# A change to a kernel

A Trainium2 kernel in raw Bass. Each change is traced through the code before it is run; then its result is given, and at the end why.

## The inputs

From the reference program:

~~~python
D_MODEL = 1024
BATCH = 1
SEQ = 512
DEPTH = 1
HEAD_DIM = 64
FOX_HEADS = 8
SB_HEADS = 4
POOL_GROUPS = 4
POOL_WINDOWS = (2, 4, 8, 16)
POOL_GROUP_DIM = 64
FOX_W = FOX_HEADS * HEAD_DIM
SB_W = SB_HEADS * HEAD_DIM
POOL_W = POOL_GROUPS * POOL_GROUP_DIM
D_MIX = FOX_W + POOL_W + SB_W
Q_BLOCK = 128
EPS = 1e-6
NEG = -1e30
IN_SPLITS = (
    FOX_W, FOX_W, FOX_W, FOX_W,
    FOX_HEADS,
    POOL_W, POOL_W,
    SB_W, SB_W, SB_W, SB_W,
)
D_IN = sum(IN_SPLITS)
DEPTH_2 = 2
N_A_LAYERS = DEPTH_2 // 2
N_B_LAYERS = DEPTH_2 - N_A_LAYERS
M_HEADS = 4
M_DV = D_MODEL // M_HEADS
M_DK = M_DV // 2
M_CHUNK = 64
GATE_CAP = 15.0
M_QK_W = M_HEADS * M_DK
M_V_W = M_HEADS * M_DV
M_IN_COLS = 2 * M_QK_W + 2 * M_V_W + 2 * M_HEADS
M_SPLITS = [M_QK_W, 2 * M_QK_W, 2 * M_QK_W + M_V_W, 2 * M_QK_W + 2 * M_V_W, 2 * M_QK_W + 2 * M_V_W + M_HEADS]
A_HEAD_DIM = 64
A_Q_HEADS = D_MODEL // A_HEAD_DIM
A_KV_HEADS = 4
A_GROUP = A_Q_HEADS // A_KV_HEADS
WINDOW = 128
PLE_DIM = 256
def setup_inputs(seed=0):
    out = dict(first_inputs(seed))
    for name, value in second_inputs(seed + 1).items():
        if name != "x":
            out[name + "_2"] = value
    return out
def setup_inputs(seed=0):
    import zlib
    import numpy as np
    out = dict(_drawn_inputs(seed))
    spreads = {}
    factors = {'norm_g': 4.388,
     'q_norm_g': 31.036,
     'k_norm_g': 26.308,
     'pool_scale': 22.882,
     'a_b_igate_2': 200.0,
     'a_head_norm_g_2': 200.0,
     'kv_b_2': 8.0,
     'b_b_q_2': 47.857,
     'b_sinks_2': 8.0,
     'b_b_o_2': 4.247,
     'ple_b_gate_2': 8.0,
     'a_b_fgate_2': 8.0}
    for name, (base, spread) in spreads.items():
        noise = np.random.default_rng([zlib.crc32(name.encode()), seed]).standard_normal(out[name].shape)
        drawn = base * np.exp(spread * noise) if base else spread * noise
        out[name] = __import__('jax').numpy.asarray(drawn.astype(out[name].dtype))
    for name, factor in factors.items():
        out[name] = (out[name] * factor).astype(out[name].dtype)
    return out
~~~

## The kernel

This version passes the check below. Parts that the changes do not touch are left out, as marked.

~~~python
from contextlib import ExitStack
import numpy as np
import concourse.bass as bass
from concourse import mybir
F32 = mybir.dt.float32
F32R = mybir.dt.float32r
I32 = mybir.dt.int32
BF16 = mybir.dt.bfloat16
ACT = mybir.ActivationFunctionType
ALU = mybir.AluOpType
P = 128
T = 512
NT = T // P
D = 1024
KD = D // P
# ... lines 16 to 19 left out
M_HEADS, M_DK, M_DV = 4, 128, 256
# ... lines 21 to 28 left out
RAW_SLOTS, W_SLOTS = 2, 4
X_PARTS = 4
WOVEN = 3
ACC = 4
PACKED_AT = {0: 0, 1: T, 3: T + 3 * P, 2: 2 * T}
# ... lines 34 to 45 left out
        self.first, self.tiles, self.per_tile, self.reader = first, tiles, per_tile, reader
        self.blocks = int(tiles * per_tile)
        self.last = first + self.blocks
        self.act_before, self.dve_before = act_before, dve_before
        self.before = act_before if reader == "act" else dve_before
# ... lines 51 to 59 left out
def constant_columns():
# ... lines 61 to 90 left out
    at, cols = {}, []
    for name, a in parts.items():
        a = np.asarray(a, np.float32)
        at[name] = (sum(x.shape[1] for x in cols), a.shape[1])
        cols.append(a)
    return at, np.ascontiguousarray(np.concatenate(cols, 1))
CONST_AT, CONSTANTS = constant_columns()
# ... lines 98 to 102 left out
PARAM_AT = {}
# ... lines 104 to 123 left out
def build(nc, x, weights, constants, params, positions, ple_in, out):
    with ExitStack() as ctx:
        def sb(name, shape, dt=F32, where=ctx):
            return where.enter_context(nc.sbuf_tensor(name, shape, dt))
        def sem(name):
            return ctx.enter_context(nc.semaphore(name))
        X = sb("X", [P, KD, T])
        A_hi = sb("A_hi", [P, KD, T], F32R)
        A_lo = sb("A_lo", [P, KD, T], F32R)
        W_raw = sb("W_raw", [P, RAW_SLOTS, KD * P])
        W_hi = sb("W_hi", [P, W_SLOTS, KD * P], F32R)
        W_lo = sb("W_lo", [P, W_SLOTS, KD * P], F32R)
        CONST = sb("CONST", [P, CONSTANTS.shape[1]])
# ... lines 137 to 143 stand in the diff
        GK = sb("GK", [P, 1])
        EPS_COL = sb("EPS_COL", [P, 2])
        HOLD, HOLD_ACT = sb("HOLD", [1, 1 + W_SLOTS]), sb("HOLD_ACT", [1, 20])
        IDENT_B, FOX_MASK_B = sb("IDENT_B", [P, P], BF16), sb("FOX_MASK_B", [P, P], BF16)
        BEFORE_B, PAST_B = sb("BEFORE_B", [P, P], BF16), sb("PAST_B", [P, P], BF16)
        BAND_MASK_B, ONE_B = sb("BAND_MASK_B", [P, 2 * P], BF16), sb("ONE_B", [3, P], BF16)
        with ExitStack() as part:
            QK = sb("QK", [P, 8, T], F32, part)
            SBQ, SBK = sb("SBQ", [P, SB_HEADS, T], F32, part), sb("SBK", [P, 2, T], F32, part)
# ... lines 153 to 171 left out
            with ExitStack() as sub:
                ATT = sb("ATT", [P, 2, PACKED], F32, sub)
                SP_T = sb("SP_T", [P, 2, PACKED], F32, sub)
        with ExitStack() as part:
            MQK = sb("MQK", [P, 8, T], F32, part)
# ... lines 177 to 182 left out
            with ExitStack() as sub:
                MG = sb("MG", [36, 3, T], F32, sub)
                ROWS = sb("ROWS", [M_HEADS, 4, T], F32, sub)
# ... lines 186 to 202 left out
        PS = ctx.enter_context(nc.psum_tensor("PS", [P, 8, T], F32))
        def const(name, width=None, row=slice(None), skip=0):
            at, full = CONST_AT[name]
            return CONST[row, at + skip:at + skip + (width or full)]
        def param(name, i=0, rows=slice(None)):
            at = PARAM_AT[name][0]
            return PARAM[rows, at + i:at + i + 1]
        x_in = [sem(f"x_in{part}") for part in range(X_PARTS)]
        c_in, c_rest, p_in, pos_in, ple_got, out_done = (sem(n) for n in (
            "c_in", "c_rest", "p_in", "pos_in", "ple_got", "out_done"))
# ... lines 213 to 215 left out
        sums_read = {"act": sem("sums_read_act"), "dve": sem("sums_read_dve")}
        by_act, by_dve = sums_read["act"], sums_read["dve"]
        a_hi, a_lo = sem("a_hi"), sem("a_lo")
        h_sq, h_hi, h_lo = sem("h_sq"), sem("h_hi"), sem("h_lo")
        p_hi, p_lo = sem("p_hi"), sem("p_lo")
# ... lines 221 to 227 stand in the diff
        v_ready = sem("v_ready")
        zeroed, hold_set = sem("zeroed"), sem("hold_set")
        stage_zeroed = sem("stage_zeroed")
        mix_ready = sem("mix_ready")
        gated = sem("gated")
# ... lines 233 to 243 left out
        m_spread, m_dec, m_scored, m_w, m_weighed, m_den_read, m_var, m_sd, m_normed, m_turned = (
            sem("m_" + n) for n in ("spread", "dec", "scored", "w", "weighed", "den_read", "var", "sd", "normed", "turned"))
# ... lines 246 to 266 left out
        def sink_at(p, h):
            at = PARAM_AT["sinks"][0]
# ... lines 269 to 275 left out
        def packed(buffer, slot, j=None, skip=0, width=None):
            if j is None:
                return buffer[:, slot, :]
            at = PACKED_AT[j] + skip
# ... lines 280 to 288 left out
        class Own:
# ... lines 290 to 295 left out
            def wait(self):
                n = self.n
                if self.loop is not None:
                    n = self.start + (self.n - self.start) + self.loop * self.per
                self.eng.wait_ge(self.s, n)
# ... lines 301 to 326 left out
        def _(pool):
            def split(n, s, use):
                r = s % RAW_SLOTS
                pool.wait_ge(w_in[r], 16 * (use + 1))
                if not early(n, W_SLOTS):
                    pool.wait_ge(block_done, n - W_SLOTS + 1)
                pool.tensor_tensor(HOLD[:, 1 + s:2 + s], HOLD[:, 0:1], HOLD[:, 0:1], ALU.add)
                pool.tensor_scalar(W_hi[:, s, :], W_raw[:, r, :], 1.0, 1.0, ALU.mult, ALU.mult).then_inc(w_hi, 1)
                pool.wait_ge(w_hi, n + 1)
                pool.tensor_tensor(W_lo[:, s, :], W_raw[:, r, :], W_hi[:, s, :].bitcast(F32),
                                   ALU.subtract).then_inc(w_lo, 1)
            pool.memset(HOLD[:], 0.0).then_inc(hold_set, 1)
            pool.wait_ge(hold_set, 1)
            uses = W_SLOTS // RAW_SLOTS
            for n in range(W_SLOTS):
                split(n, n, n // RAW_SLOTS)
            with pool.Fori(1, N_BLOCKS // W_SLOTS) as g:
                for s in range(W_SLOTS):
                    split(g * W_SLOTS + s, s, g * uses + s // RAW_SLOTS)
            for n in range(N_BLOCKS // W_SLOTS * W_SLOTS, N_BLOCKS):
                split(n, n % W_SLOTS, n // RAW_SLOTS)
        @block.tensor
        def _(pe):
            def product(phase, hi, lo, ready, ready_at, beside=None, woven=False,
                        between=None):
                ph = PLAN[phase]
                per = max(1, int(ph.per_tile))
                pe.wait_ge(by_act, ph.act_before)
                if ph.dve_before:
# ... lines 356 to 362 stand in the diff
                            if k == 0:
# ... lines 364 to 369 stand in the diff
                        if between and k == 0:
                            between()
                def tile(i, j):
                    if woven and early(i, WOVEN):
# ... lines 374 to 378 left out
                    bank = j % ACC
                    if not early(i, ACC):
                        pe.wait_ge(sums_read[ph.reader], ph.before + i - ACC + 1)
                    for b in range(per):
                        slot = (ph.first + j * per + b) % W_SLOTS
                        pe.wait_ge(w_lo, i * per + (ph.first + b + 1))
                        for k in range(KD):
                            kk = b * KD + k
                            if early(i, 1):
                                pe.wait_ge(ready, ready_at + kk + 1)
                            w = slice(k * P, k * P + P)
                            first, last = kk == 0, kk == per * KD - 1
                            pe.matmul(PS[:, bank, :], W_hi[:, slot, w], hi[:, kk, :], start=first, stop=False)
                            pe.matmul(PS[:, bank, :], W_lo[:, slot, w], hi[:, kk, :], start=False, stop=False)
                            done = pe.matmul(PS[:, bank, :], W_hi[:, slot, w], lo[:, kk, :], start=False, stop=last)
# ... lines 394 to 396 left out
                grouped(pe, ph.tiles, tile, ACC)
# ... lines 398 to 401 left out
            def turn_values(phase, at):
                ph = PLAN[phase]
                def turn(i):
                    pe.wait_ge(by_act, ph.before + i + 1)
                    if i >= 2:
                        pe.wait_ge(v_ready, at + i - 1)
                    for t in range(NT):
                        mm = pe.transpose(PS[:, beside_bank(i), t * P:t * P + P], SQ[:, i % 2, t * P:t * P + P],
                                          const("ident"))
                    mm.then_inc(turned, 1)
                return turn
            def angles():
                pe.wait_ge(pos_float, 1)
                pe.matmul(PS[:, 6, :], const("one", row=slice(0, 1)), POS_F[:], start=True, stop=True).then_inc(pos_wide, 1)
            def norm_columns(source, at):
                for t in range(NT):
                    mm = pe.matmul(PS[:, 5, at + t:at + t + 1], source[:, t * P:t * P + P], const("mean", 1), start=True,
# ... lines 419 to 426 stand in the diff
                norm_columns(SQSUM, NT).then_inc(stats_done, 1)
                spread_rstd(0)
            def head_norm(i):
                if i == 0:
                    pe.wait_ge(c_rest, 16)
                pe.wait_ge(qk_sq, i + 1)
                if i >= 2:
                    pe.wait_ge(qk_sd, i - 1)
                pe.matmul(PS[:, beside_bank(i), :], const("head_mean"), SQ[:, i % 2, :], start=True,
                          stop=True).then_inc(qk_ms, 1)
            def softmax_attention(S, keys, stage, values, mask, log_gates=None):
                PR_, PT_, O_, Q_ = stage
                def turn_outputs(p):
                    pe.wait_ge(S.o_read, p * 2 + 2)
                    for t in range(NT):
                        mm = pe.transpose(PS[:, 2, t * P:t * P + P], O_[:, t, :], const("ident"))
                    mm.then_inc(S.pair_turned, 1)
                def pair(p, k_tile, next_k=None, first=False, last=None):
                    def u(n):
                        return p * 8 + n
                    def scores(pair_, n, k_tile):
                        h, i = n // NT, n % NT
                        first, width = keys(i)
                        bank = 3 + n % 3
# ... lines 451 to 460 left out
                        mm = pe.matmul(PS[:, bank, width - mw:width], IDENT_B[:], mask[:, mask.shape[1] - mw:], start=False,
                                       stop=True)
                        mm.then_inc(S.scored, 1)
                    def transposes(n):
                        first, width = keys(n % NT)
# ... lines 466 to 468 left out
                        for j in range(width // P):
                            mm = pe.transpose(PS[:, 6 + n % 2, j * P:j * P + P], PR_[:, n % 2, j * P:j * P + P],
                                              const("ident"))
                        mm.then_inc(S.turned, 1)
                    def weigh(n):
# ... lines 474 to 478 left out
                        for j in range(width // P):
                            mm = pe.matmul(PS[:, h, i * P:i * P + P], PT_[:, n % 2, j * P:j * P + P],
# ... lines 481 to 500 left out
            def pool_product():
                for c in range(2):
                    pe.wait_ge(pooled, c + 1)
                    at = PARAM_AT["w_pool"][0] + c * P
                    pe.matmul(PS[:, 6 + c, :], PARAM[:, at:at + P], POOLED[:, c, :], start=True,
                              stop=True).then_inc(pool_done, 1)
            def stick_scores(h):
# ... lines 508 to 511 left out
                for j in range(NT):
                    mm = pe.matmul(packed_scores(h, j), SBK[:, h // 2, j * P:j * P + P], SBQ[:, h, j * P:T],
                                   start=j != 3, stop=True, skip_group_check=True)
                mm.then_inc(sb_scored, 1)
            def stick_breaking():
                def sums(h, tiles=range(NT)):
                    pe.wait_ge(sb_sp, NT * (h + 1))
                    for j in tiles:
# ... lines 520 to 524 left out
                        mm = pe.matmul(packed_scores(h, j)[:, 0:P], IDENT_B[:], BEFORE_B[:], start=False, stop=True,
# ... lines 526 to 528 left out
                def gate(i):
                    ph = PLAN["late1"]
                    slot = (ph.first + i) % W_SLOTS
# ... lines 532 to 540 left out
                def weigh(h):
                    c, half = h // 2, slice(h % 2 * HD, h % 2 * HD + HD)
                    pe.wait_ge(sb_att, h + 1)
                    for j in range(NT):
                        mm = pe.matmul(PS[half, 6 + c, j * P:T], V1[:, j, 4 + c, half], packed(ATT, h % 2, j),
# ... lines 546 to 564 left out
            def memory_columns():
                pe.wait_ge(v_ready, 14)
                pe.wait_ge(m_rows, 1)
                for t in range(NT):
                    for r in range(2):
                        mm = pe.transpose(PS[:, 6, (t * 2 + r) * M_HEADS:(t * 2 + r + 1) * M_HEADS],
                                          ROWS[:, r * 3, t * P:t * P + P], const("ident", M_HEADS, slice(0, M_HEADS)))
                mm.then_inc(m_cols_turned, 1)
            def spread_maxima(h):
# ... lines 574 to 578 left out
                for bank in (plain, plain + 1):
                    mm = pe.matmul(PS[:, bank, :], const("select", P, slice(0, M_HEADS), h * P), ROWS[:, 2, :],
                                   start=True, stop=True)
                for t in range(NT):
                    mm = pe.matmul(PS[:, plain + 1, t * P:t * P + P], IDENT_B[:], PAST_B[:], start=False,
                                   stop=True, skip_group_check=True)
                mm.then_inc(m_spread, 1)
            def matrix_memory():
                def scores(h):
                    if h:
                        pe.wait_ge(m_w, h)
                    for j in range(NT):
                        mm = pe.matmul(packed_scores(1, j), MQK[:, 2 * h + 1, j * P:j * P + P], MQK[:, 2 * h, j * P:T],
                                       start=j != 3, stop=True, skip_group_check=True)
                    mm.then_inc(m_scored, 1)
                def weigh(h):
# ... lines 595 to 599 left out
                    for i in range(NT):
                        for j in range(i + 1):
                            weights = packed(DEC, h, j, (i - j) * P, P)
                            pe.matmul(memory_out(h, i), weights, V2[:, j, h, 0:M_DV], start=j == 0, stop=j == i)
                            mm = pe.matmul(PS[:, 3, i:i + 1], weights, V2[:, j, h, M_DV:M_DV + 1], start=j == 0,
                                           stop=j == i)
                    mm.then_inc(m_weighed, 1)
# ... lines 607 to 613 left out
            def turn_memory(f):
                h, c = f // 2, f % 2
                pe.wait_ge(m_normed, NT * (3 if f in (3, 4) else h + 1))
                if f == 5:
                    pe.wait_ge(m_den_read, M_HEADS)
                for t in range(NT):
# ... lines 620 to 632 stand in the diff
                product(phase, A_hi, A_lo, a_lo, KD * A_STAGE[stage], beside=beside, woven=woven,
                        between=between)
            def project(l, i):
                ph = PLAN[f"proj{l}"]
                n, quarter = ph.first + i // 4, i % 4
                if i == 0:
# ... lines 639 to 645 stand in the diff
                    slot = n % W_SLOTS
                    pe.matmul(PS[:, i % ACC, :], W_hi[:, slot, w], P_hi[:, k, :], start=k == 0, stop=False)
                    pe.matmul(PS[:, i % ACC, :], W_lo[:, slot, w], P_hi[:, k, :], start=False, stop=False)
                    mm = pe.matmul(PS[:, i % ACC, :], W_hi[:, slot, w], P_lo[:, k, :], start=False, stop=k == 1)
                mm.then_inc(block_done if quarter == 3 else proj_part, 1)
            def mlp(l):
# ... lines 652 to 659 stand in the diff
                ph = PLAN["rope3"]
                pe.wait_ge(by_act, ph.before + i + 1)
                if i >= 2:
                    pe.wait_ge(roped, i - 1)
                pe.matmul(PS[:, beside_bank(i), :], const("rope"), RAWQ[:, i % 2, :], start=True,
# ... lines 665 to 722 left out
        def _(act):
            own = Own(act, act_own)
            held, tables = [0], [8]
            def sums(phase, step):
                ph = PLAN[phase]
                def tile(i, j):
                    act.wait_ge(block_done, (i + 1) * int(ph.per_tile) + ph.first)
                    step(i, PS[:, j % ACC, :], ph.before + i)
                grouped(act, ph.tiles, tile, ACC)
            def split(source, k, stage, ready, at):
                act.wait_ge(ready, at)
                act.activation(A_hi[:, k, :], source, ACT.Copy).then_inc(a_hi, 1)
            def hold():
                at = held[0] = held[0] % 8 + 1
                act.activation(HOLD_ACT[:, at:at + 1], HOLD_ACT[:, 0:1], ACT.Copy)
            def load_table(func):
                at = tables[0] = tables[0] + 1
                act.activation(HOLD_ACT[:, at:at + 1], HOLD_ACT[:, 0:1], func)
            def log_one_plus_exp(dst, src):
                own(act.activation(dst, src, ACT.Abs))
                own.wait()
                own(act.activation(dst, dst, ACT.Exp, scale=-1.0))
                own.wait()
                return act.activation(dst, dst, ACT.Ln, bias=1.0)
# ... lines 747 to 751 left out
            def first_norm():
                act.wait_ge(zeroed, 1)
                load_table(ACT.Sqrt)
                for k in range(KD):
                    if k % (KD // X_PARTS) == 0:
                        act.wait_ge(x_in[k // (KD // X_PARTS)], 16)
                    if k >= 2:
                        act.wait_ge(sq_added, k - 1)
                    act.activation(SQ[:, k % 2, :], X[:, k, :], ACT.Square).then_inc(sq_ready, 1)
                act.wait_ge(stats_done, 1)
                act.activation(SMALL[:, 48:52], PS[:, 5, NT:2 * NT], ACT.Sqrt, bias=EPS_COL[:, 0:1]).then_inc(sd_ready, 1)
                for k in range(KD):
                    split(MIX[:, k % 2, :], k, 0, mix_ready, k + 1)
            def fox_gates(i, bank, at):
                act.activation(FF[:, 0, :], bank[0:FOX_HEADS], ACT.Identity, bias=param("b_f", 0, slice(0, FOX_HEADS))).then_inc(by_act, 1)
                act.wait_ge(by_act, at + 1)
                log_one_plus_exp(FF[:, 1, :], FF[:, 0, :]).then_inc(fox_soft, 1)
            def head_sd(i):
                act.wait_ge(qk_ms, i + 1)
                if i >= 2:
                    act.wait_ge(qk_normed, i - 1)
                act.activation(MIX[:, i % 2, :], PS[:, 4 + i % 2, :], ACT.Sqrt, bias=EPS_COL[:, 0:1]).then_inc(qk_sd, 1)
            def fox_qk(i, bank, at):
                act.activation(QK[:, i, :], bank, ACT.Copy).then_inc(by_act, 1)
                act.wait_ge(by_act, at + 1)
                if i >= 2:
                    act.wait_ge(qk_ms, i - 1)
                act.activation(SQ[:, i % 2, :], QK[:, i, :], ACT.Square).then_inc(qk_sq, 1)
                if i:
                    head_sd(i - 1)
            def sb_pool(i, bank, at):
                if i < 2:
                    act.activation(SBQ[0:HD, 2 * i, :], bank[0:HD], ACT.Copy, scale=QK_SCALE)
                    act.activation(SBQ[HD:P, 2 * i + 1, :], bank[HD:P], ACT.Copy, scale=QK_SCALE).then_inc(by_act, 1)
                elif i < 4:
                    act.activation(SBK[:, i - 2, :], bank, ACT.Copy).then_inc(by_act, 1)
                else:
                    act.activation(PX[:, i - 4, PAD:], bank, ACT.Copy).then_inc(by_act, 1)
            def values(at_v, bias=False):
                def step(i, bank, at):
                    if i >= 2:
                        act.wait_ge(turned, at_v + i - 1)
                    if bias:
                        act.activation(SQ[:, i % 2, :], bank, ACT.Identity, bias=param("b_v", i)).then_inc(by_act, 1)
                    else:
                        act.activation(SQ[:, i % 2, :], bank, ACT.Copy).then_inc(by_act, 1)
# ... lines 798 to 803 left out
            def softmax_attention(S, keys, stage, mixed_at=None, sinks=False):
                PR_, PT_, Q_ = stage
# ... lines 806 to 886 left out
            def memory_gates(i, bank, at):
                act.activation(MG[:, 0, :], bank[0:36], ACT.Identity, bias=param("b_gates", 0, slice(0, 36))).then_inc(by_act, 1)
                act.wait_ge(by_act, at + 1)
                act.activation(MG[:, 1, :], MG[:, 0, :], ACT.Tanh, scale=1.0 / CAP).then_inc(m_tanh, 1)
# ... lines 891 to 895 left out
            def memory_columns():
# ... lines 897 to 899 left out
                act.activation(MCOL[:, :, 1, :], cols[:, :, 1, :], ACT.Exp, scale=-1.0).then_inc(m_cols, 1)
                act.wait_ge(m_cols, 1)
            def decays():
                for h in range(M_HEADS):
                    act.wait_ge(m_spread, h + 1)
                    plain = spread_bank(h)
                    for j in range(NT):
                        u = MCOL[:, j, 0, h:h + 1]
                        if j + 1 < NT:
                            act.activation(packed(DEC, h, j, P), PS[:, plain, (j + 1) * P:T], ACT.Exp, bias=u)
                        last = act.activation(packed(DEC, h, j, 0, P), PS[:, plain + 1, j * P:j * P + P], ACT.Exp, bias=u)
                    last.then_inc(m_dec, 1)
            def matrix_memory():
                load_table(ACT.Sqrt)
                for h in range(M_HEADS):
                    act.wait_ge(m_var, h + 1)
                    act.activation(SMALL[:, 12 + 4 * h:16 + 4 * h], SMALL[:, 12 + 4 * h:16 + 4 * h], ACT.Sqrt,
                                   bias=EPS_COL[:, 1:2]).then_inc(m_sd, 1)
                for f in range(KD):
                    split(MIX[:, f % 2, :], f, 3, mix_ready, 16 + f + 1)
            def squares(phase, n):
                ph = PLAN[phase]
# ... lines 922 to 938 stand in the diff
                    base = HALF_FF * (2 * l + half)
                    def hidden(i, bank, at):
                        slot = (i if isinstance(i, int) else at_j[0]) % 2
                        if not early(i, 2):
                            act.wait_ge(h_sq, i + (base - 1))
                        act.activation(RELU[:, slot, :], bank, ACT.Relu).then_inc(by_act, 1)
                        act.wait_ge(h_sq, i + (base + 1))
                        hold()
                        act.activation(H_hi[:, i, :], SQR[:, slot, :], ACT.Copy).then_inc(h_hi, 1)
                    ph = PLAN[f"up{l}{letter}"]
                    at_j = [0]
                    def tile(i, j):
                        at_j[0] = j
                        act.wait_ge(block_done, i + (ph.first + 1))
                        hidden(i, PS[:, j, :], None)
                    grouped(act, ph.tiles, tile, ACC)
# ... lines 955 to 960 left out
            def embed(l):
                ph = PLAN[f"proj{l}"]
                def projected(i):
                    if i % 4 == 3:
                        act.wait_ge(block_done, ph.first + i // 4 + 1)
                    else:
                        act.wait_ge(proj_part, 6 * l + i // 4 * 3 + i % 4 + 1)
                    act.activation(PROJ[:, i, :], PS[:, i % ACC, :], ACT.Copy).then_inc(by_act, 1)
# ... lines 969 to 1040 left out
        def _(dve):
# ... lines 1042 to 1045 left out
            def prepare():
# ... lines 1047 to 1052 left out
                dve.memset(EPS_COL[:, 0:1], EPS).then_inc(zeroed, 1)
                dve.wait_ge(zeroed, 1)
            def angles():
# ... lines 1056 to 1061 left out
                own.wait()
                own(dve.tensor_scalar(TURN[:], ANG[:], 1.0 / two_pi, magic, ALU.mult, ALU.add))
                own.wait()
                own(dve.tensor_scalar(TURN[:], TURN[:], magic, None, ALU.subtract))
                own.wait()
                for c in (c1, c2, c3):
                    own(dve.scalar_tensor_tensor(out=ANG[:], in0=TURN[:], scalar=-c, in1=ANG[:], op0=ALU.mult, op1=ALU.add))
                    own.wait()
                top = float(np.nextafter(np.float32(np.pi), np.float32(0)))
                own(dve.tensor_scalar(ANG[:], ANG[:], top, -top, ALU.min, ALU.max))
                own.wait()
                own(dve.tensor_scalar(ROT_TMP[:], ANG[:], float(np.pi / 2), -two_pi, ALU.is_gt, ALU.mult))
                own.wait()
                dve.scalar_tensor_tensor(out=TURN[:], in0=ANG[:], scalar=float(np.pi / 2), in1=ROT_TMP[:], op0=ALU.add,
                                         op1=ALU.add).then_inc(angle_ready, 1)
                dve.wait_ge(angle_ready, 1)
                dve.tensor_scalar(TURN[:], TURN[:], top, -top, ALU.min, ALU.max).then_inc(angle_ready, 1)
            def add_square(i, n_before):
                dve.wait_ge(sq_ready, n_before + i + 1)
                if i:
                    dve.wait_ge(sq_added, n_before + i)
                dve.tensor_tensor(SQSUM[:], SQSUM[:], SQ[:, i % 2, :], ALU.add).then_inc(sq_added, 1)
# ... lines 1084 to 1104 stand in the diff
                    dve.scalar_tensor_tensor(out=MIX[:, k % 2, :], in0=X[:, k, :], scalar=param("norm_g", k), in1=PS[:, 6, :],
                                             op0=ALU.mult, op1=ALU.mult).then_inc(mix_ready, 1)
                    if k:
                        low_part(k - 1, 0, MIX[:, (k - 1) % 2, :])
                low_part(KD - 1, 0, MIX[:, (KD - 1) % 2, :])
            def running_sum(out, rows_in):
                n = out.shape[0]
                return dve.tensor_tensor_scan(out, MEAN[0:n, :], rows_in, 0.0, ALU.mult, ALU.add)
            def fox_gates():
                dve.wait_ge(fox_soft, 1)
                own(dve.scalar_tensor_tensor(out=FF[:, 2, :], in0=FF[:, 0, :], scalar=0.0, in1=FF[:, 1, :], op0=ALU.min,
                                             op1=ALU.subtract))
                own.wait()
                own(running_sum(FF[:, 1, :], FF[:, 2, :]))
                own.wait()
                own(dve.tensor_scalar(FF[:, 0, :], FF[:, 1, :], -1.0, None, ALU.mult))
                own.wait()
                for part in range(3):
                    dve.tensor_copy(FF_PART[:, part, :], FF[:, 0, :]).then_inc(fox_rows, 1)
                    if part < 2:
                        dve.wait_ge(fox_rows, part + 1)
                        own(dve.tensor_tensor(FF[:, 0, :], FF[:, 0, :], FF_PART[:, part, :], ALU.subtract))
                        own.wait()
            def fox_qk():
                for i in range(8):
                    dve.wait_ge(qk_sd, i + 1)
                    own(dve.reciprocal(MIX[:, i % 2, :], MIX[:, i % 2, :]))
                    own.wait()
                    g = GK[:, 0:1] if i < 4 else param("k_norm_g")
                    dve.scalar_tensor_tensor(out=QK[:, i, :], in0=QK[:, i, :], scalar=g, in1=MIX[:, i % 2, :],
                                             op0=ALU.mult, op1=ALU.mult).then_inc(qk_normed, 1)
# ... lines 1136 to 1220 left out
            def stick_breaking():
                def softplus(h):
# ... lines 1223 to 1225 left out
                    dve.scalar_tensor_tensor(out=packed(SP_T, h % 2), in0=packed_scores(h), scalar=0.0, in1=packed(ATT, h % 2),
                                             op0=ALU.max, op1=ALU.add).then_inc(sb_sp1, 1)
                    dve.wait_ge(sb_sp1, h + 1)
                    for j in range(NT):
                        diagonal = packed(SP_T, h % 2, j)[:, 0:P]
                        dve.tensor_tensor(diagonal, diagonal, const("before_mul"), ALU.mult).then_inc(sb_sp, 1)
                def low(k):
                    low_part(k, KD, mixed1(k))
                def mix(c):
                    dve.wait_ge(sb_weighed, 2 * c + 2)
                    dve.wait_ge(late_gates, 1)
                    dve.tensor_tensor(mixed1(6 + c), PS[:, 6 + c, :], G1[:, 6 + c, :], ALU.mult).then_inc(mix_ready, 1)
                softplus(0)
                softplus(1)
                for c in range(2):
                    dve.tensor_tensor(mixed1(4 + c), PX[:, c, PAD:], G1[:, 4 + c, :], ALU.mult).then_inc(mix_ready, 1)
# ... lines 1242 to 1244 left out
                    low(k)
                for c in range(2):
                    mix(c)
                    if c:
                        low(6)
# ... lines 1250 to 1260 stand in the diff
                    dve.wait_ge(block_done, ph.first + (i + 1) * ph.per_tile)
                    if scale and not bias:
                        dve.scalar_tensor_tensor(out=X[:, i, :], in0=X[:, i, :], scalar=scale, in1=PS[:, i % ACC, :],
# ... lines 1264 to 1293 stand in the diff
                    dve.wait_ge(centred, KD * n + k + 1)
                    dve.tensor_tensor(X[:, k, :], X[:, k, :], PS[:, 6, :], ALU.mult).then_inc(normed, 1)
# ... lines 1296 to 1302 stand in the diff
                    base, ph = HALF_FF * (2 * l + half), PLAN[f"up{l}{letter}"]
                    def tile(i, j):
                        slot = j % 2
                        dve.wait_ge(by_act, i + (ph.before + 1))
                        if not early(i, 2):
                            dve.wait_ge(h_lo, i + (base - 1))
                        dve.tensor_tensor(SQR[:, slot, :], RELU[:, slot, :], RELU[:, slot, :], ALU.mult).then_inc(h_sq, 1)
                        dve.wait_ge(h_hi, i + (base + 1))
                        dve.tensor_tensor(H_lo[:, i, :], SQR[:, slot, :], H_hi[:, i, :].bitcast(F32),
                                          ALU.subtract).then_inc(h_lo, 1)
                    grouped(dve, ph.tiles, tile, ACC)
                    if half == 1:
                        dve.wait_ge(p_hi, l + 1)
                        dve.tensor_tensor(P_lo[:], RELU[:], P_hi[:].bitcast(F32), ALU.subtract).then_inc(p_lo, 1)
# ... lines 1317 to 1320 left out
            def embed(l):
                ph = PLAN[f"gate{l}"]
                for i in range(KD):
                    dve.wait_ge(by_act, ph.before + i + 1)
                    dve.tensor_tensor(GATE[:, i, :], GATE[:, i, :], PROJ[:, i, :], ALU.mult).then_inc(gated, 1)
                    dve.wait_ge(gated, KD * l + i + 1)
                    dve.tensor_tensor(X[:, i, :], X[:, i, :], GATE[:, i, :], ALU.add).then_inc(embedded, 1)
# ... lines 1328 to 1348 left out
            def matrix_memory():
# ... lines 1350 to 1354 left out
                def small(name, h, i=None):
                    at = {"sd": 12, "r": 28}[name] + NT * h
                    return SMALL[:, at:at + NT] if i is None else SMALL[:, at + i:at + i + 1]
                den = SMALL[:, 44:48]
                def statistics(h):
                    r, var = small("r", h), small("sd", h)
# ... lines 1361 to 1425 left out
            dve.tensor_copy(IDENT_B[:], const("ident"))
# ... lines 1427 to 1430 left out
            dve.tensor_copy(ONE_B[:], const("one", P, slice(0, 3)))
# ... lines 1432 to 1512 left out
    def col(v, at=0):
# ... lines 1514 to 1559 left out
~~~

## The check

Each version is built for the chip and then run in the instruction-level simulator with its race detector on. The run must end, and the outputs must be finite and agree with the reference within bounds. A version can fail by a data race, a semaphore race, a deadlock, NaN or inf, wrong values, a read of memory that it has not written, or a refusal by the build. The simulator fills memory that was never written with NaN and refuses most reads of bytes that still belong to an earlier tile. The race detector takes semaphore waits and drains, with what follows from them, as order. Queue order serves between TensorE's matmuls and transposes, except in the row-tile case below; on another engine it does not order a compute instruction's write after an earlier compute instruction's read, whatever the distance. It also counts as data races, when nothing orders them, two engines on one PSUM bank and 32-partition quadrant, reads included; two matmuls from different row tiles of one tiling mode into one bank and quadrant; and two Pool instructions in which different Q7 cores both read or both write the same 16 partitions, the cores being counted from each operand's start partition. A wait on an engine's compute instruction covers its earlier compute instructions. Most reads of SBUF or PSUM bytes last written under another tensor's name are refused, padding included.

## Change 1, to the kernel above

~~~diff
--- before.py
+++ after.py
@@ -137,7 +137,7 @@
         PARAM = sb("PARAM", [P, N_PARAMS])
         SUM, SQSUM = sb("SUM", [P, T]), sb("SQSUM", [P, T])
         SQ = sb("SQ", [P, 2, T])
-        MEAN, RSTD = sb("MEAN", [P, T]), sb("RSTD", [P, T])
+        MEAN = sb("MEAN", [P, T])
         COS, SIN = sb("COS", [P, T]), sb("SIN", [P, T])
         MIX = sb("MIX", [P, 2, T])
         SMALL = sb("SMALL", [P, 64])
@@ -221,7 +221,8 @@
         sq_ready, sum_added, sq_added = sem("sq_ready"), sem("sum_added"), sem("sq_added")
         stats_done, mean_ready = sem("stats_done"), sem("mean_ready")
         var_ready, sd_ready = sem("var_ready"), sem("sd_ready")
-        diag_ready, rstd_ready = sem("diag_ready"), sem("rstd_ready")
+        rstd_cols, rstd_ready = sem("rstd_cols"), sem("rstd_ready")
+        mean_cols = sem("mean_cols")
         centred, normed, x_ready = sem("centred"), sem("normed"), sem("x_ready")
         act_own, dve_own = sem("act_own"), sem("dve_own")
         turned = sem("turned")
@@ -356,7 +357,7 @@
                     pe.wait_ge(by_dve, ph.dve_before)
                 def weave():
                     for k in range(KD):
-                        pe.wait_ge(ready, ready_at + k + 1)
+                        pe.wait_ge(a_hi, ready_at + k + 1)
                         w = slice(k * P, k * P + P)
                         for i in range(WOVEN):
                             slot = (ph.first + i) % W_SLOTS
@@ -364,6 +365,9 @@
                                 pe.wait_ge(w_lo, ph.first + i + 1)
                             pe.matmul(PS[:, i, :], W_hi[:, slot, w], hi[:, k, :], start=k == 0, stop=False)
                             pe.matmul(PS[:, i, :], W_lo[:, slot, w], hi[:, k, :], start=False, stop=False)
+                        pe.wait_ge(a_lo, ready_at + k + 1)
+                        for i in range(WOVEN):
+                            slot = (ph.first + i) % W_SLOTS
                             done = pe.matmul(PS[:, i, :], W_hi[:, slot, w], lo[:, k, :], start=False, stop=k == KD - 1)
                             if k == KD - 1:
                                 done.then_inc(block_done, 1)
@@ -419,8 +423,11 @@
                                    stop=True)
                 return mm
             def spread_rstd(n):
-                pe.wait_ge(diag_ready, NT * (n + 1))
-                pe.matmul(PS[:, 6, :], const("one"), RSTD[:], start=True, stop=True).then_inc(rstd_ready, 1)
+                pe.wait_ge(rstd_cols, n + 1)
+                for t in range(NT):
+                    mm = pe.matmul(PS[:, 6, t * P:t * P + P], SMALL[:, 48 + t:49 + t].broadcast_to([P, P]), const("ident"),
+                                   start=True, stop=True)
+                mm.then_inc(rstd_ready, 1)
             def first_norm():
                 pe.wait_ge(c_in, 16)
                 pe.wait_ge(sq_added, KD)
@@ -620,13 +627,13 @@
                     mm = pe.transpose(PS[:, TURNED_BANK[f], t * P:t * P + P], H2F[:, h, t, c * P:c * P + P],
                                       const("ident"))
                 mm.then_inc(m_turned, 1)
-            def layer_stats(n, behind_sums=lambda: None, behind_rstd=lambda: None):
-                pe.wait_ge(sum_added, KD * (n + 1))
+            def layer_stats(n, before_sums=lambda: None, behind_rstd=lambda: None):
+                before_sums()
+                pe.wait_ge(sum_added, (KD - 1) * (n + 1))
+                norm_columns(SUM, 0).then_inc(mean_cols, 1)
+                pe.wait_ge(sq_added, KD + (KD - 1) * (n + 1))
+                norm_columns(SQSUM, NT).then_inc(stats_done, 1)
                 pe.matmul(PS[:, 4, :], const("mean"), SUM[:], start=True, stop=True).then_inc(mean_ready, 1)
-                norm_columns(SUM, 0)
-                pe.wait_ge(sq_added, KD * (n + 2))
-                norm_columns(SQSUM, NT).then_inc(stats_done, 1)
-                behind_sums()
                 spread_rstd(n + 1)
                 behind_rstd()
             def from_a(phase, stage, beside=None, woven=False, between=None):
@@ -639,7 +646,9 @@
                     pe.wait_ge(p_lo, l + 1)
                 if quarter == 0:
                     pe.wait_ge(w_lo, n + 1)
-                if i >= ACC:
+                if i < ACC:
+                    pe.wait_ge(by_dve, ph.dve_before - ACC + i + 1)
+                else:
                     pe.wait_ge(by_act, ph.before + i - ACC + 1)
                 for k in range(2):
                     w = slice((quarter * 2 + k) * P, (quarter * 2 + k + 1) * P)
@@ -652,8 +661,7 @@
                 for half, letter in enumerate("ab"):
                     from_a(f"up{l}{letter}", f"ln{2 * l}", woven=half == 0)
                     product(f"down{l}{letter}", H_hi, H_lo, h_lo, HALF_FF * (2 * l + half))
-                layer_stats(2 * l + 1, lambda: [project(l, i) for i in (0, 1)],
-                            lambda: [project(l, i) for i in range(2, KD)])
+                layer_stats(2 * l + 1, lambda: project(l, 0), lambda: [project(l, i) for i in range(1, KD)])
             def embed(l):
                 from_a(f"gate{l}", f"ln{2 * l + 1}", woven=True)
             def rope_swap(i):
@@ -922,17 +930,17 @@
                 load_table(ACT.Sqrt)
                 for i in range(KD):
                     act.wait_ge(by_dve, ph.before + i + 1)
-                    if i >= 2:
-                        act.wait_ge(sq_added, KD * (n + 1) + i - 1)
-                    act.activation(SQ[:, i % 2, :], X[:, i, :], ACT.Square).then_inc(sq_ready, 1)
+                    if i >= 3:
+                        act.wait_ge(sq_added, KD + (KD - 1) * n + i - 2)
+                    act.activation(SQ[:, i % 2, :] if i else PS[:, 6, :], X[:, i, :], ACT.Square).then_inc(sq_ready, 1)
             def layer_norm(n, g, b, stage, between=lambda k: None):
                 act.wait_ge(var_ready, n + 1)
                 act.activation(SMALL[:, 48:52], SMALL[:, 56:60], ACT.Sqrt, bias=EPS_COL[:, 1:2]).then_inc(sd_ready, 1)
                 between(0)
                 for k in range(KD):
                     act.wait_ge(normed, KD * n + k + 1)
+                    act.activation(A_hi[:, k, :], X[:, k, :], ACT.Identity, scale=param(g, k), bias=param(b, k)).then_inc(a_hi, 1)
                     act.activation(X[:, k, :], X[:, k, :], ACT.Identity, scale=param(g, k), bias=param(b, k)).then_inc(x_ready, 1)
-                    split(X[:, k, :], k, stage, x_ready, KD * n + k + 1)
                     between(k + 1)
             def mlp(l):
                 for half, letter in enumerate("ab"):
@@ -1084,21 +1092,16 @@
             def mix_slot(k, stage_at):
                 if k >= 2:
                     dve.wait_ge(a_lo, stage_at + k - 1)
-            def diagonals(n):
+            def reciprocal_columns(n):
                 rstd = SMALL[:, 48:52]
                 dve.wait_ge(sd_ready, n + 1)
-                own(dve.reciprocal(rstd, rstd))
-                own.wait()
-                for t in range(NT):
-                    dve.tensor_scalar(RSTD[:, t * P:t * P + P], const("ident"), SMALL[:, 48 + t:49 + t], None,
-                                      ALU.mult).then_inc(diag_ready, 1)
+                dve.reciprocal(rstd, rstd).then_inc(rstd_cols, 1)
             def first_norm():
                 for k in range(KD):
                     add_square(k, 0)
                 dve.wait_ge(p_in, 16)
                 own(dve.tensor_scalar(GK[:, 0:1], param("q_norm_g"), QK_SCALE, None, ALU.mult))
-                dve.wait_ge(c_in, 16)
-                diagonals(0)
+                reciprocal_columns(0)
                 dve.wait_ge(rstd_ready, 1)
                 for k in range(KD):
                     mix_slot(k, 0)
@@ -1250,11 +1253,16 @@
                 low(7)
             def residual(phase, n=None, scale=None, bias=None):
                 ph = PLAN[phase]
-                if n is not None:
-                    own(dve.memset(SUM[:], 0.0))
-                    own(dve.memset(SQSUM[:], 0.0))
-                    own.wait()
+                def add_square_to(i):
+                    if i:
+                        dve.wait_ge(sq_ready, KD * (n + 1) + i + 1)
+                        if i > 1:
+                            dve.wait_ge(sq_added, KD + (KD - 1) * n + i - 1)
+                        out = PS[:, 6, :] if i + 1 < KD else SQSUM[:]
+                        dve.tensor_tensor(out, PS[:, 6, :], SQ[:, i % 2, :], ALU.add).then_inc(sq_added, 1)
                 for i in range(KD):
+                    if n is not None and i:
+                        add_square_to(i - 1)
                     if bias:
                         own(dve.tensor_scalar(X[:, i, :], X[:, i, :], scale, param(bias, i), ALU.mult, ALU.add))
                         own.wait()
@@ -1264,30 +1272,31 @@
                                                  op0=ALU.mult, op1=ALU.add).then_inc(by_dve, 1)
                     else:
                         dve.tensor_tensor(X[:, i, :], X[:, i, :], PS[:, i % ACC, :], ALU.add).then_inc(by_dve, 1)
-                    if n is not None:
+                    if n is not None and i:
                         dve.wait_ge(by_dve, ph.before + i + 1)
-                        if i:
-                            dve.wait_ge(sum_added, KD * n + i)
-                        dve.tensor_tensor(SUM[:], SUM[:], X[:, i, :], ALU.add).then_inc(sum_added, 1)
-                        if i:
-                            add_square(i - 1, KD * (n + 1))
+                        if i > 1:
+                            dve.wait_ge(sum_added, (KD - 1) * n + i - 1)
+                        out = PS[:, 7, :] if i + 1 < KD else SUM[:]
+                        dve.tensor_tensor(out, PS[:, 7, :] if i > 1 else X[:, 0, :], X[:, i, :],
+                                          ALU.add).then_inc(sum_added, 1)
                 if n is not None:
-                    add_square(KD - 1, KD * (n + 1))
+                    add_square_to(KD - 1)
             def layer_norm(n, stage_at):
                 mean, square, var = SMALL[:, 48:52], SMALL[:, 52:56], SMALL[:, 56:60]
                 def centre(k):
                     dve.tensor_tensor(X[:, k, :], X[:, k, :], PS[:, 4, :], ALU.subtract).then_inc(centred, 1)
-                dve.wait_ge(stats_done, n + 2)
+                dve.wait_ge(mean_cols, n + 1)
                 own(dve.tensor_copy(mean, PS[:, 5, 0:NT]))
                 own.wait()
                 own(dve.tensor_tensor(square, mean, mean, ALU.mult))
                 own.wait()
+                dve.wait_ge(stats_done, n + 2)
                 own(dve.tensor_tensor(var, PS[:, 5, NT:2 * NT], square, ALU.subtract))
                 own.wait()
                 dve.tensor_scalar(var, var, 0.0, None, ALU.max).then_inc(var_ready, 1)
+                reciprocal_columns(n + 1)
                 dve.wait_ge(mean_ready, n + 1)
                 centre(0)
-                diagonals(n + 1)
                 centre(1)
                 dve.wait_ge(rstd_ready, n + 2)
                 for k in range(KD):
@@ -1296,7 +1305,9 @@
                     if k + 2 < KD:
                         centre(k + 2)
                     if k:
+                        dve.wait_ge(x_ready, KD * n + k)
                         low_part(k - 1, stage_at, X[:, k - 1, :])
+                dve.wait_ge(x_ready, KD * (n + 1))
                 low_part(KD - 1, stage_at, X[:, KD - 1, :])
             def mlp(l):
                 for half, letter in enumerate("ab"):
~~~

### Trace

1. The hunks, in order.
   - RSTD goes from SBUF, leaving `MEAN`.
   - `diag_ready` becomes `rstd_cols`, and `mean_cols` is new.
   - `weave` waits on `a_hi` for the two hi products and on `a_lo` for the third (banks 0 to 2).
   - `spread_rstd` writes bank 6 by four matmuls over a broadcast SMALL column and the identity.
   - `layer_stats` splits the column sums in bank 5 between `mean_cols` and `stats_done`, and moves the bank 4 mean and the projections.
   - `project` waits on `by_dve` for i below 4.
   - ACT `squares` puts square 0 in bank 6. ACT `layer_norm` writes A_hi straight from X before X is rewritten in place.
   - `diagonals` becomes `reciprocal_columns`; DVE loses a `c_in` wait.
   - `residual` accumulates in banks 6 and 7. DVE `layer_norm` reads the mean after `mean_cols` and waits on `x_ready` before `low_part`.

2. `weave`. Do A_hi reads start before A_hi is written? `pe.wait_ge(a_hi, ready_at + k + 1)` uses `KD * A_STAGE[stage]`, the count used for `a_lo`. ACT increments `a_hi` once per k, as `low_part` is counted once per k. The lo product then waits for `a_lo`. With k = 0 the `w_lo` wait stays in the first inner loop. The group in each bank still starts at k = 0 and stops at k = 7 with `lo`, so banks 0 to 2 accumulate as before. This closes.

3. `spread_rstd`. The stationary operand is SMALL column 48 + t, repeated over 128 columns, and the moving operand is the identity, so out[m, c] = sum over p of r[p]·I[p, c] = r[c]. Every row gets rstd, as intended. `rstd_cols` reaches 1 in the first norm and n + 2 in layer norm n, which matches `n + 1` with argument n + 1. The removed DVE wait on `c_in` guarded the identity read; PE itself waits `pe.wait_ge(c_in, 16)` in `first_norm`. DVE's reciprocal writes SMALL in place and PE waits on it. Values and order close.

4. The counts in `residual`. `sum_added` gets one increment for each of i = 1..7, so 7 per n. At i = 2 the wait is 7n + 1 and at i = 7 it is 7n + 6, and PE waits for 7(n + 1). `sq_added` starts at 8 from `first_norm` and gets 7 per n. `add_square_to(2)` waits for 8 + 7n + 1, and PE waits for 8 + 7(n + 1). `sq_ready` stays at 8 per n, and for i = 1 the wait 8(n + 1) + 2 covers both squares 0 and 1. All counts can be met.

5. Operands in banks 6 and 7. Each DVE add takes one PSUM input (`PS[:, 6, :]` with SQ, `PS[:, 7, :]` with X), so the Trainium skill's PSUM page, which allows VectorE one PSUM tensor input, is respected. The writes are fp32. At i = 1 bank 7 is written from X[0] + X[1] before anything reads it; at i = 7 the result goes to SUM. ACT's write of square 0 in bank 6 waits for `by_dve` of this residual, so DVE's earlier bank 6 reads are covered. ACT's next use of SQ slot 1, at i = 3, waits for 8 + 7n + 1, which is the add of square 1. These close.

6. `project(l, 0)` now goes before the sums. Bank 0's last residual read is i = 4; the wait is `dve_before - 4 + 0 + 1`, the fifth of eight increments if `dve_before` ends at the residual. Its definition is left out, so this is conditional. DVE is then on banks 1 to 3, not 0. Does it deadlock? `project(1)` and later follow `spread_rstd`, which needs `sd_ready`, and ACT gives that before `between(0)`. No cycle shows.

7. Bank 5 in `layer_stats`. PE runs `norm_columns(SUM, 0).then_inc(mean_cols, 1)`, then `pe.wait_ge(sq_added, KD + (KD - 1) * (n + 1))`, then `norm_columns(SQSUM, NT)`. Both calls write `PS[:, 5, at + t:at + t + 1]`: columns 0 to 3, then 4 to 7, of bank 5, on all partitions. DVE runs `dve.wait_ge(mean_cols, n + 1)` and then `dve.tensor_copy(mean, PS[:, 5, 0:NT])`. `stats_done` is waited for only after the copy and the multiplication. Is the copy ordered against the second set of matmuls?
   - Matmuls before copy: the copy waits only for `mean_cols`, which is attached to the last matmul of the first set. Nothing earlier in DVE's queue waits for `stats_done` n + 2.
   - Copy before matmuls: PE's only wait in between is `sq_added`. Its last increment for n = 0, to 15, comes from `add_square_to(7)`, which DVE issues before the copy. It says nothing of the copy.
   So PE writes bank 5 while DVE may read it, in all four quadrants. Disjoint columns do not help: the Trainium skill's PSUM page says that a TensorE write and a VectorE access in one bank and quadrant collide whatever the address. Before the change, one wait on `stats_done` covered both sets. The pair is unordered on every layer norm, and close in time as well, since PE is ready for its second set about when the copy starts.

8. ACT `layer_norm`. `A_hi[:, k, :]` is computed by reading `X[:, k, :]`, and the next ACT instruction writes `X[:, k, :]` in place. No wait stands between. On ACT queue order does not order a write after an earlier read under this check, and `a_hi` is not awaited by ACT there. Before the change, X was written first and `split` waited for `x_ready`. This is a second unordered pair on X, for k = 0 to 7.

9. DVE `low_part` waits for `x_ready` of its k, and the original wait for A_hi lies in left-out lines. `centre(0)` waits for the bank 4 mean through `mean_ready`; that matmul follows the SUM sums on PE. These add nothing new.

10. Weighing. The counts can be met, the arithmetic is right and the operands are legal, so values, hangs and the build are not in doubt. The first fault met is in the first layer norm: DVE's mean copy from bank 5 beside PE's square columns in bank 5, with no wait either way. The in-place rewrite of X after the A_hi read may be another data race a little later. The forecast is that the race detector stops the run at bank 5.

Verdict before the run: it fails with a data race (chance of passing: 3 in 100).

### Result

The version failed with a data race.

~~~text
PsumBankConflict: PSUM bank conflict (core 0): DVE READ(PS) and the earlier PE WRITE(PS) both use PSUM bank 5, partitions 0-31, and nothing orders them: the earlier instruction is PE instruction #2283 and engine DVE is only synchronized with PE instructions through #2279.
Prior Instruction I-2912 :  PE Matmult out=[dt.float32@PS_set+2567:[[4096, 128], [1, 1]]] in=[dt.float32@CONST_set+128:[[2211, 128], [1, 1]], dt.float32@SQSUM_set+384:[[512, 128], [1, 128]]] start_tensor_calc=True stop_tensor_calc=True tile_size=(128, 128) tile_position=(0, 0)  update:S[stats_done]++1
Current Instruction I-9444 : DVE TensorCopy wait:S[mean_cols]>=1 out=[dt.float32@SMALL_set+48:[[64, 128], [1, 4]]] in=[dt.float32@PS_set+2560:[[4096, 128], [1, 4]]]  update:S[dve_own]++1
~~~

## Trying a fix

Step 7 found this: PE #2283, the `SQSUM` matmul under `stats_done`, writes bank 5 beside DVE's copy I-9444, synchronized only through #2279. The mean columns need another bank; 7 is free after `sum_added`. Step 8's rewrite of X gets a wait after the A_hi read.

~~~diff
--- before.py
+++ after.py
@@ -418,7 +418,7 @@
                 pe.wait_ge(pos_float, 1)
                 pe.matmul(PS[:, 6, :], const("one", row=slice(0, 1)), POS_F[:], start=True, stop=True).then_inc(pos_wide, 1)
-            def norm_columns(source, at):
+            def norm_columns(source, at, bank=5):
                 for t in range(NT):
-                    mm = pe.matmul(PS[:, 5, at + t:at + t + 1], source[:, t * P:t * P + P], const("mean", 1), start=True,
+                    mm = pe.matmul(PS[:, bank, at + t:at + t + 1], source[:, t * P:t * P + P], const("mean", 1), start=True,
                                    stop=True)
                 return mm
@@ -631,5 +631,5 @@
                 before_sums()
                 pe.wait_ge(sum_added, (KD - 1) * (n + 1))
-                norm_columns(SUM, 0).then_inc(mean_cols, 1)
+                norm_columns(SUM, 0, 7).then_inc(mean_cols, 1)
                 pe.wait_ge(sq_added, KD + (KD - 1) * (n + 1))
                 norm_columns(SQSUM, NT).then_inc(stats_done, 1)
@@ -743,5 +743,5 @@
             def hold():
                 at = held[0] = held[0] % 8 + 1
-                act.activation(HOLD_ACT[:, at:at + 1], HOLD_ACT[:, 0:1], ACT.Copy)
+                return act.activation(HOLD_ACT[:, at:at + 1], HOLD_ACT[:, 0:1], ACT.Copy)
             def load_table(func):
                 at = tables[0] = tables[0] + 1
@@ -941,4 +941,6 @@
                     act.wait_ge(normed, KD * n + k + 1)
                     act.activation(A_hi[:, k, :], X[:, k, :], ACT.Identity, scale=param(g, k), bias=param(b, k)).then_inc(a_hi, 1)
+                    own(hold())
+                    own.wait()
                     act.activation(X[:, k, :], X[:, k, :], ACT.Identity, scale=param(g, k), bias=param(b, k)).then_inc(x_ready, 1)
                     between(k + 1)
@@ -1287,5 +1289,5 @@
                     dve.tensor_tensor(X[:, k, :], X[:, k, :], PS[:, 4, :], ALU.subtract).then_inc(centred, 1)
                 dve.wait_ge(mean_cols, n + 1)
-                own(dve.tensor_copy(mean, PS[:, 5, 0:NT]))
+                own(dve.tensor_copy(mean, PS[:, 7, 0:NT]))
                 own.wait()
                 own(dve.tensor_tensor(square, mean, mean, ALU.mult))
~~~

`sum_added` orders DVE's last access to bank 7 before PE's mean columns, and `mean_cols` orders those before the copy, while the square columns stay in bank 5. Waiting on the `hold` write covers the earlier A_hi read before X is rewritten. No existing semaphore target changes except through `own`, which counts itself. The main risks are a left-out user of bank 7 and a further fault in parts the run had not reached. A pass is likely. Chance of passing: 82 in 100.

The patched version passed the check.

The pass confirms that the version with the mean columns in bank 7 and the squares in bank 5 meets the check; it was not run on a chip. The two sets of columns no longer share a bank, which cures the bank conflict, and the early mean copy stays. How `own` counts lies partly in left-out lines, so the patch rested on them as well. The hunk for step 8 costs ACT one extra instruction and one wait per k.

## Why change 1 failed

The rule that decides the case is in the check and in the Trainium skill's PSUM page: two engines on one bank and quadrant conflict when nothing orders them, disjoint columns included. Before the change, the single wait on `stats_done` ahead of the copy covered both sets of columns.

For the rewrite of X, the check's rule is that ACT's queue order does not order a write after an earlier read.

On a chip, an overlap in one bank raises `PSUM_COLLISION` (status 1004), and the page reports mostly wrong data for colliding reads.

The trace in hindsight. Step 7 decided it: the bank, the missing wait and `sq_added` at 15 all recount correctly. The message confirms the bank and the missing order; it does not mention `sq_added`.

Step 8's pair on X was never reported: the first run stopped at bank 5, and the patched version has a wait there. Step 10's "another data race a little later" is therefore neither confirmed nor refuted by a message.

The numbers in steps 4 to 6 hold on a recount. Step 5's "Each DVE add takes one PSUM input" is false for the sum at i = 1, which adds X[0] and X[1] and takes none; the limit of one still holds. Step 6 rested on the unseen `dve_before` and step 9 on the unseen body of `low_part`; the patch touches neither, and the patched version passed.

To carry over. When one completion wait is split into two so that a reader can start early, check whether the producer's later writes go to the same PSUM bank and 32-partition quadrant as the early read with nothing else to order the two; different columns of that bank do not separate them.
